# A change to a kernel

A Trainium2 kernel in Tile. Each change is traced through the code before it is run; then its result is given, and at the end why.

## The inputs

From the reference program:

~~~python
D_MODEL = 1024
BATCH = 1
SEQ = 512
DEPTH = 1
CTX_LEN = 256
GRID_W = 64
CHUNK = 64
EPS = 1e-6
GLA_HEADS = 4
GLA_DK = 64
GLA_DV = 128
GLA_INNER = GLA_HEADS * GLA_DV
GLA_RANK = 16
GLA_GATE_NORM = 16.0
SSD_HEADS = 8
SSD_P = 64
SSD_N = 64
SSD_GROUPS = 2
SSD_INNER = SSD_HEADS * SSD_P
SSD_CONV_DIM = SSD_INNER + 2 * SSD_GROUPS * SSD_N
CONV_K = 3
D_MIX = GLA_INNER + SSD_INNER
D_FF = -(-8 * D_MODEL // (3 * 256)) * 256
PROJ_SIZES = (GLA_HEADS * GLA_DK, GLA_HEADS * GLA_DK, GLA_INNER, GLA_INNER, 2 * GLA_RANK,
              SSD_INNER, SSD_CONV_DIM, 2 * SSD_HEADS)
D_IN_PROJ = sum(PROJ_SIZES)
PROJ_SPLITS = tuple(int(s) for s in np.cumsum(PROJ_SIZES)[:-1])
DEPTH_2 = 2
N_BRANCH = 4
BRANCH_WIDTH = 256
HEAD_DIM = 64
N_HEADS = BRANCH_WIDTH // HEAD_DIM
MLA_Q_RANK = 256
MLA_KV_RANK = 128
MLA_NOPE_DIM = 64
MLA_ROPE_DIM = 32
MLA_V_DIM = BRANCH_WIDTH // N_HEADS
ROPE_BASE = 10000.0
CONV_CH = BRANCH_WIDTH
CONV_WIDTH = 31
FORGET_BIAS_INIT = 3.0
TOP_K = 2
def setup_inputs(seed=0):
    out = dict(first_inputs(seed))
    for name, value in second_inputs(seed + 1).items():
        if name != "x":
            out[name + "_2"] = value
    return out
def setup_inputs(seed=0):
    import zlib
    import numpy as np
    out = dict(_drawn_inputs(seed))
    spreads = {}
    factors = {'conv_b': 4.02,
     'gla_bg_f': 2.769,
     'gla_bg_b': 2.969,
     'b_gate_2': 8.0,
     'b_forget_2': 56.232,
     'mla_q_norm_2': 8.0,
     'mla_kv_norm_2': 8.0,
     'conv_b_2': 6.546,
     'conv_ln_g_2': 7.291,
     'conv_ln_b_2': 8.0,
     'b_router_group_2': 4.623,
     'b_router_expert_2': 6.121}
    for name, (base, spread) in spreads.items():
        noise = np.random.default_rng([zlib.crc32(name.encode()), seed]).standard_normal(out[name].shape)
        drawn = base * np.exp(spread * noise) if base else spread * noise
        out[name] = jnp.asarray(drawn.astype(out[name].dtype))
    for name, factor in factors.items():
        out[name] = (out[name] * factor).astype(out[name].dtype)
    return out
~~~

## The kernel

This version passes the check below. Parts that the changes do not touch are left out, as marked.

~~~python
from contextlib import ExitStack, nullcontext
import numpy as np
import concourse.bass as bass
import concourse.tile as tile
from concourse import mybir
F32 = mybir.dt.float32
F32R = mybir.dt.float32r
BF = mybir.dt.bfloat16
I32 = mybir.dt.int32
AF = mybir.ActivationFunctionType
OP = mybir.AluOpType
AX = mybir.AxisListType.X
PSUM = bass.MemoryType.PSUM
DRAM = bass.MemoryType.DRAM
D = 1024
T = 512
TC = 256
TA = T + TC
NEG = -1.0e30
FF = 2816
NFT = FF // 128
# ... lines 22 to 27 stand in the diff
        self.parts = []
        self.n = 0
    def add(self, name, a):
        a = np.ascontiguousarray(a)
        self.at[name] = self.n
        self.parts.append(a)
        self.n += a.shape[-1]
def per_part(v):
    return np.asarray(v).reshape(-1, 128).T
def kpack(w):
    k, n = w.shape
# ... lines 39 to 41 left out
def pack(i):
    i = {k: np.asarray(v) for k, v in i.items()}
    a = {}
    a["x"] = i["x"].reshape(T, D)
    a["ctx"] = i["ctx"].reshape(TC, D)
    a["cT"] = np.ascontiguousarray(np.stack([per_part(i["c"][0]), per_part(i["c_ctx"])], axis=2))
    w = kpack(i["w_mod"][0]).reshape(128, 8, 24, 256).transpose(2, 0, 1, 3)
    a["wmod"] = np.ascontiguousarray(w).reshape(24, 128, 2048)
    wi = kpack(i["w_in"][0])
    q, k, v, r, lr, z, xbc, dt = np.split(wi, np.cumsum([256, 256, 512, 512, 32, 512, 768])[:7], axis=2)
    lrdt = np.concatenate([lr, dt], axis=2)
    units = [xbc[:, :, 0:256], xbc[:, :, 256:512], xbc[:, :, 512:768], lrdt, k, v[:, :, :256], v[:, :, 256:], q,
             r[:, :, :256], r[:, :, 256:], z[:, :, :256], z[:, :, 256:]]
    a["win"] = flat(units)
    wg = np.zeros((32, 512), np.float32)
# ... lines 57 to 64 left out
    wd = kpack(i["w_down"][0])
    a["wdn"] = flat([wd[:, 11 * s + k0:11 * s + k1, 512 * h:512 * h + 512]
                     for s in range(2) for h in range(2) for k0, k1 in ((0, 4), (4, 8), (8, 11))])
    C0, C1, C2 = consts()
    V = C1
# ... lines 70 to 79 left out
    V = C2
    for l in range(2):
        g = lambda n: i[n + "_2"][l]
        w = kpack(g("w_in"))
        cq, ckv, kr, sb, cv, fx, ff, gt = np.split(w, np.cumsum([256, 128, 32, 768, 512, 768, 4])[:7], axis=2)
        swp = lambda m: np.concatenate([m[..., 16:], m[..., :16]], axis=-1)
        units = [cq]
# ... lines 87 to 98 left out
        wb = [kpack(m) for m in g("w_branch")]
# ... lines 100 to 103 left out
        ge = np.concatenate([g("w_exp_gate").reshape(32, 8, 128, 256), g("w_exp_up").reshape(32, 8, 128, 256)], axis=3)
        a[f"weg{l}"] = np.ascontiguousarray(ge.transpose(0, 2, 1, 3)).reshape(32, 128, 4096)
        de = g("w_exp_down").reshape(32, 2, 128, 1024)
# ... lines 107 to 120 left out
    R = Cols()
# ... lines 122 to 131 left out
    a["rows"] = np.concatenate(R.parts)
    return a, (C0, C1, C2), R
def consts():
# ... lines 135 to 137 left out
    C0, C1, C2 = Cols(), Cols(), Cols()
    C0.add("ident", (r == c).astype(f))
    C0.add("ones", np.ones((128, 128), f))
    C0.add("mnb", np.where(r >= c, 0, NEG).astype(f))
    C1.add("trif", (r <= c).astype(f))
    C1.add("trib", (r >= c).astype(f))
    C1.add("mnf", np.where(r <= c, 0, NEG).astype(f))
    C1.add("mgl", ((r < c) + 2.0 * (r == c)).astype(f))
    s = np.zeros((128, 2), f)
    for g in range(4):
        s[32 * g, 0] = 1
        s[32 * g + 1, 1] = 1
    C1.add("sel", s)
    C1.add("selb", np.repeat(s[:, :1], 128, axis=1))
    C1.add("hm", np.stack([(p < 64), (p >= 64)], axis=1).astype(f))
# ... lines 153 to 159 stand in the diff
    C2.add("sgn", np.where(p % 32 < 16, -1.0, 1.0).reshape(128, 1).astype(f))
    return C0, C1, C2
class K:
    def __init__(self, tc, aps, out, C, R, dbg=None):
        self.tc, self.nc, self.i, self.out = tc, tc.nc, aps, out
        self.R, self.C, self.dbg = R, C, dbg
        self.ct = {}
        self.es = ExitStack()
        self.cst = self.es.enter_context(tc.tile_pool(name="cst", bufs=1))
        self.wraw = self.es.enter_context(tc.tile_pool(name="wraw", bufs=3))
        self.wsp = self.es.enter_context(tc.tile_pool(name="wsp", bufs=6))
        self.small = self.es.enter_context(tc.tile_pool(name="small", bufs=3))
        self.xp = self.es.enter_context(tc.tile_pool(name="xp", bufs=1, reuse_waits="tile"))
        self.consts(0, self.cst)
    def pair(self):
        return [self.xp.tile([128, 8, T], F32R, name=n) for n in ("xH", "xL")]
    def dump(self, name, ap):
        if self.dbg is not None and name in self.dbg:
            self.nc.gpsimd.dma_start(self.dbg[name], ap)
    def flat_ap(self, name, off, p, n):
        t = self.i[name]
        return bass.AP(tensor=t.tensor, offset=t.offset + off, ap=[[n, p], [1, n]])
    def load(self, name, off, n):
        R = self.wraw.tile([128, 2048], F32, name="R")
        self.last = self.nc.sync.dma_start(R[:, :n], self.flat_ap(name, off, 128, n))
        return R
    def row(self, name, off, n, p=128):
        t = self.i["rows"]
        return bass.AP(tensor=t.tensor, offset=t.offset + self.R.at[name] + off, ap=[[0, p], [1, n]])
# ... lines 189 to 196 left out
    def con(self, name, n=128):
        return self.vec(name, 0, n)
    def split(self, ap, n, lo=None):
        nc = self.nc
        H = self.wsp.tile([128, 512], F32R, name="H")
        L = self.wsp.tile([128, 512], F32R, name="L")
# ... lines 203 to 205 left out
    def mm3(self, out, aH, aL, bH, bL, first, last):
        mm = self.nc.tensor.matmul
        mm(out, aH, bH, start=first, stop=False)
        mm(out, aH, bL, start=False, stop=False)
        mm(out, aL, bH, start=False, stop=last)
    def held(self, R, kt, w, WH, WL, lo=None):
# ... lines 212 to 219 left out
    def halves(self, R, kt, w, lo=None):
        v = R[:, :kt * w].rearrange("p (k w) -> p k w", w=w)
        hk = 512 // w
        res = []
        for k0 in range(0, kt, hk):
            k1 = min(kt, k0 + hk)
            H, L = self.split(R[:, k0 * w:k1 * w], (k1 - k0) * w, lo and lo[k0 // hk])
            Hv, Lv = (t[:, :(k1 - k0) * w].rearrange("p (k w) -> p k w", w=w) for t in (H, L))
            res += [(Hv[:, k - k0], Lv[:, k - k0]) for k in range(k0, k1)]
        return res
    def o1(self, R, kt, w, cts, toks, alloc, evac, lo=None):
        self.o1_s(self.halves(R, kt, w, lo), kt, cts, toks, alloc, evac)
    def o1_s(self, ks, kt, cts, toks, alloc, evac):
        for ci, (c0, m) in enumerate(cts):
# ... lines 234 to 240 left out
    def o2a(self, R, kt, w, tts, alloc, evac, lo=None):
        self.o2a_s(self.halves(R, kt, w, lo), kt, tts, alloc, evac, 0, w)
    def o2a_s(self, ks, kt, tts, alloc, evac, c0, n):
        for (xH, xL), t, to in tts:
# ... lines 245 to 260 left out
        R = self.load(name, off, n * 512)
        for H, L in self.halves(R, n, 512):
# ... lines 263 to 269 left out
        for k, (H, L) in enumerate(ks, k0):
# ... lines 271 to 275 left out
        for _ in range(3):
# ... lines 277 to 282 left out
        for _ in range(3):
# ... lines 284 to 291 left out
        R = k.load("wmod", u * 128 * 2048, 2048)
        p = self.bank()
        Rv = R.rearrange("p (k w) -> p k w", w=256)
        for kt in range(8):
# ... lines 296 to 302 left out
        rows = []
# ... lines 304 to 334 left out
def block1_start(k):
    tc, nc = k.tc, k.nc
    V, A, G = nc.vector, nc.scalar, nc.gpsimd
    i = k.i
    xtp = k.xtp
    hH, hL = k.pair()
    cH = xtp.tile([128, 8, TC], F32R, name="cH")
    cL = xtp.tile([128, 8, TC], F32R, name="cL")
    with ExitStack() as es:
        P = lambda name, bufs, **kw: es.enter_context(tc.tile_pool(name=name, bufs=bufs, reuse_waits="tile", **kw))
        pp = P("pp", 2, space=PSUM)
        ps = P("ps", 2, space=PSUM)
        mp, m1 = P("mod", 2), P("mod1", 1)
# ... lines 348 to 357 left out
        def tokens(n):
            ts = ((0, 1), (2, 3), (4, 5), ())[n]
            for t in ts:
                nc.sync.dma_start(xin[t], (i["x"] if t < 4 else i["ctx"])[128 * (t % 4):128 * (t % 4) + 128])
            for t in ts:
                A.activation(junk, xin[t], AF.Square, accum_out=ss[:, t:t + 1])
            if ts:
                c = slice(ts[0], ts[1] + 1)
                V.tensor_scalar(ss[:, c], ss[:, c], 1.0 / D, 1e-6, op0=OP.mult, op1=OP.add)
                k.rsqrt(rst[:, c], ss[:, c], 2)
                A.activation(xin[ts[0]], xin[ts[0]], AF.Copy, scale=rst[:, ts[0]:ts[0] + 1])
                V.tensor_scalar(xin[ts[1]], xin[ts[1]], rst[:, ts[1]:ts[1] + 1], None, op0=OP.mult)
# ... lines 370 to 373 left out
        for kt in range(8):
            p = pp.tile([128, TA], F32, name="bk2", bufs=3)
            for t in range(6):
                nc.tensor.transpose(p[:, t * 128:t * 128 + 128], xin[t][:, kt * 128:kt * 128 + 128], k.con("ident"))
# ... lines 378 to 388 left out
def block1_mixer(k, hl, hc):
    tc, nc = k.tc, k.nc
    V, A, G = nc.vector, nc.scalar, nc.gpsimd
    mm = nc.tensor.matmul
    i = k.i
    ident = k.con("ident")
    with ExitStack() as es:
        P = lambda name, bufs, **kw: es.enter_context(tc.tile_pool(name=name, bufs=bufs, reuse_waits="tile", **kw))
# ... lines 397 to 401 left out
        off = 0
# ... lines 403 to 418 left out
        sm = lambda name, n=16: one.tile([128, 6, n], F32, name=name)
# ... lines 420 to 436 left out
            wg = ep.tile([32, 512], F32, name="wg")
# ... lines 438 to 443 left out
                xp = cvp.tile([128, 10, 66], F32, name="xp")
# ... lines 445 to 477 left out
                    q = pp.tile([128, TA], F32, name="tq", bufs=1)
# ... lines 479 to 571 left out
            rt = k.xtp.tile([128, 4, 512], F32, name="rt", tag="cH")
# ... lines 573 to 657 left out
        pv = rb()
# ... lines 659 to 663 left out
        rv = nc.values_load(fi[0:1, 0:1], min_val=0, max_val=8192)
        with tc.If(rv > 0):
            with tc.For_i(0, 128, 1) as it:
                ci = one.tile([128, 2, 2, 4], F32, name="ci")
# ... lines 668 to 695 left out
        k.xr = k.es.enter_context(tc.tile_pool(name="xrp", bufs=1, side="right", reuse_waits="tile")).tile([128, 4, D], F32, name="xr")
# ... lines 697 to 727 left out
            py = ps.tile([128, 512], F32, name="py", bufs=2)
# ... lines 729 to 802 left out
        for kt in range(8):
# ... lines 804 to 812 left out
                pw = [ps.tile([128, 512], F32, name="py", bufs=2), ps.tile([128, 512], F32, name="py", bufs=2),
                      md.bank(), ps.tile([128, 512], F32, name="psy")]
        off = k.o2b_part("wout", 0, 4, oH, oL, 0, pw, 0, 8)
    return oH, oL, pw, off
def block1_tail(k, oH, oL, pw, off):
    tc, nc = k.tc, k.nc
    V, A, G = nc.vector, nc.scalar, nc.gpsimd
    i = k.i
    xr = k.xr
    with ExitStack() as es:
        es.enter_context(k.mpool)
        P = lambda name, bufs, **kw: es.enter_context(tc.tile_pool(name=name, bufs=bufs, reuse_waits="tile", **kw))
        one, two = P("one", 1), P("two", 2)
        ident = k.con("ident")
# ... lines 827 to 829 left out
        def evac(half, first=True, last=True):
# ... lines 831 to 840 left out
            v, w, rs = (two.tile([128, 1], F32, name=n, bufs=4) for n in ("rv", "rw", "rr"))
# ... lines 842 to 852 left out
        off = k.o2b_part("wout", off, 4, oH, oL, 0, pw, 4, 8)
# ... lines 854 to 887 left out
        first = [k.load("wff", f * 128 * 2048, 2048) for f in range(2)]
        w0 = [k.xtp.tile([128, 8, 256], F32R, name=n) for n in ("cH", "cL")]
        first = [k.held(first[0], 8, 256, *w0), k.halves(first[1], 8, 256)]
# ... lines 891 to 900 left out
        off = 0
# ... lines 902 to 940 left out
        self.st = {}
# ... lines 942 to 945 left out
    def half(self, t, h):
        k = self.k
        if t not in self.st:
            self.st[t] = k.small.tile([128, 2, 6], F32, name="bst", bufs=4)
        k.nc.vector.bn_stats(self.st[t][:, h], k.xr[:, t, 512 * h:512 * h + 512])
    def finish(self, t):
        self.apply(t, *self.stats(t))
    def stats(self, t):
        k, nc = self.k, self.k.nc
        V, A, G = nc.vector, nc.scalar, nc.gpsimd
        small = lambda name, n=1: k.small.tile([128, n], F32, name=name, bufs=4)
        v, w, r, n = small("lnv"), small("lnw"), small("lnr"), small("lnn")
        st = self.st.pop(t)
# ... lines 959 to 976 left out
        V, A, G = nc.vector, nc.scalar, nc.gpsimd
# ... lines 978 to 985 left out
    V, A, G = nc.vector, nc.scalar, nc.gpsimd
# ... lines 987 to 990 left out
    for yd in k.yd:
# ... lines 992 to 995 left out
    G.dma_start(pi, bass.AP(tensor=t.tensor, offset=t.offset, ap=[[0, 128], [1, T]]))
# ... lines 997 to 999 left out
    V.tensor_scalar(n, n, 12582912.0, None, op0=OP.subtract)
# ... lines 1001 to 1006 left out
    lim = 3.1415925
# ... lines 1008 to 1011 left out
    V.tensor_scalar(n, a, float(np.pi), None, op0=OP.is_gt)
# ... lines 1013 to 1016 left out
    V.tensor_copy(k.oneb, k.con("ones"))
# ... lines 1018 to 1024 left out
        pv = p.rearrange("p (c t) -> p c t", c=4)
# ... lines 1026 to 1028 left out
def layer_mix(k, l):
    tc, nc = k.tc, k.nc
    V, A, G = nc.vector, nc.scalar, nc.gpsimd
    mm = nc.tensor.matmul
    i, xr = k.i, k.xr
    ident = k.con("ident")
    with ExitStack() as es:
        P = lambda name, bufs, **kw: es.enter_context(tc.tile_pool(name=name, bufs=bufs, reuse_waits="tile", **kw))
# ... lines 1037 to 1046 left out
        s1 = P("s1", 1)
        xH, xL = k.pair()
# ... lines 1049 to 1054 left out
        off = 0
# ... lines 1056 to 1073 left out
        gb = s1.tile([128, 2, 36], F32, name="gb")
# ... lines 1075 to 1088 left out
        hb = s1.tile([128, 32], F32, name="hb")
# ... lines 1090 to 1098 left out
        pick = s1.tile([128, 4], BF, name="pick")
# ... lines 1100 to 1115 left out
        for kt in range(8):
# ... lines 1117 to 1155 left out
        def qkv(v, lo=None):
# ... lines 1157 to 1172 left out
        A.activation(fa[fr], krf[fr], AF.Abs, bias=bfc)
        A.activation(fa[fr], fa[fr], AF.Exp, scale=-1.0)
        A.activation(fa[fr], fa[fr], AF.Ln, bias=1.0)
        V.tensor_scalar(fm[fr], krf[fr], bfc, 0.0, op0=OP.add, op1=OP.min)
        V.tensor_sub(fa[fr], fa[fr], fm[fr])
        G.memset(one[fr], 1.0)
        V.tensor_tensor_scan(fs[fr], one[fr], fa[fr], 0.0, op0=OP.mult, op1=OP.add)
# ... lines 1180 to 1185 left out
        R = k.load(f"mla{l}", 0, 1536)
        conv(8)
        qt, kt = k.big([4, 512]), k.big([4, 512])
# ... lines 1189 to 1232 left out
        pv = pbank()
# ... lines 1234 to 1240 left out
        pr = pbank()
# ... lines 1242 to 1342 left out
        for kt in range(8):
# ... lines 1344 to 1351 left out
        wt, rt = ptt(), ptt()
        wg = wt[:, :288].rearrange("p (k n) -> p k n", n=36)
# ... lines 1354 to 1358 left out
        def settle(t):
            pl = (pbank if t % 2 else obank)()
            for h in range(2):
# ... lines 1362 to 1364 left out
                xT = tgt()
# ... lines 1366 to 1385 left out
        for c in range(4):
            R = k.load(f"wo{l}", c * 128 * 2048, 2048)
            if c < 2:
                k.o2a(R, 8, 256, mt, bank, oev(c))
            elif c == 2:
                ks.append(k.held(R, 8, 256, k.big([8, 256], F32R), k.big([8, 256], F32R)))
            else:
                ks.append(k.halves(R, 8, 256))
        for t in range(4):
            for c in (2, 3):
                k.o2a_s(ks[c - 2], 8, mt[t:t + 1], bank, oev(c), 0, 256)
            if t:
                settle(t - 1)
        settle(3)
        k.dump(f"xm{l}", xr)
def layer_moe(k, l):
    tc, nc = k.tc, k.nc
    V, A, G = nc.vector, nc.scalar, nc.gpsimd
    mm = nc.tensor.matmul
# ... lines 1405 to 1439 stand in the diff
            V.scalar_tensor_tensor(oh, oh, -100.0, it[:, None, 0:n].to_broadcast([128, 4, n]), op0=OP.mult, op1=OP.add)
            mi = rt([4], "mi")
            V.tensor_reduce(mi, oh, axis=AX, op=OP.min)
            V.tensor_tensor(oh, oh, mi[:, :, None].to_broadcast([128, 4, n]), op=OP.is_equal)
        bc = lambda a, n: a[:, :, None].to_broadcast([128, 4, n])
        og, gm = rt([4, 4], "og"), rt([4], "gm")
# ... lines 1446 to 1452 stand in the diff
        m1, m2 = rt([4], "m1"), rt([4], "m2")
        M = [rt([4, 32], "M0"), rt([4, 32], "M1")]
        first(se, 32, M[0], m1)
        V.scalar_tensor_tensor(se, M[0], 2 * NEG, se, op0=OP.mult, op1=OP.add)
# ... lines 1457 to 1632 stand in the diff
        def combine(ST, y, ln=None):
            for t in range(4):
                for h in range(2):
                    p = gb()
                    for b in range(2):
                        mm(p, ST[:, 128 * t:128 * t + 128], y[:, b, h], start=b == 0, stop=b == 1)
                    x = xr[:, t, 512 * h:512 * h + 512]
                    if ln is None:
                        V.tensor_add(x, x, p)
                    else:
                        V.scalar_tensor_tensor(x, x, 0.0, p, op0=OP.add, op1=OP.add, accum_out=ln.sums(t, h))
                if ln:
# ... lines 1645 to 1662 stand in the diff
                n = nc.sync.dma_start(ya[:, j], yd[T * j + 128 * t:T * j + 128 * t + 128])
                for put in puts:
# ... lines 1665 to 1747 stand in the diff
def body(tc, aps, out, C, R, dbg=None):
    k = K(tc, aps, out, C, R, dbg)
    nc = k.nc
    with k.es:
        dp = k.es.enter_context(tc.tile_pool(name="dp", bufs=1, space=DRAM))
        k.xd = [dp.tile([T, D], F32, name=f"xd{l}") for l in range(2)]
        k.yd = [dp.tile([2 * T, D], F32, name=f"yd{l}") for l in range(2)]
        if aps.get("x1") is None:
            with tc.tile_pool(name="xtp", bufs=1) as k.xtp, tc.tile_pool(name="c1", bufs=1) as k.c1p:
# ... lines 1757 to 1759 left out
        else:
            k.xr = k.es.enter_context(tc.tile_pool(name="xrp", bufs=1, side="right", reuse_waits="tile")).tile([128, 4, D], F32, name="xr")
            nc.sync.dma_start(k.xr, aps["x1"].rearrange("(t p) d -> p t d", p=128))
        k.c2 = k.es.enter_context(tc.tile_pool(name="c2", bufs=1, reuse_waits="tile"))
        k.consts(2, k.c2)
        k.cos, k.sin = (k.c2.tile([128, T], F32, name=n) for n in ("cos", "sin"))
        k.strib, k.oneb = (k.c2.tile([128, 128], BF, name=n) for n in ("strib", "oneb"))
        bp = k.es.enter_context(tc.tile_pool(name="big", bufs=8, reuse_waits="tile"))
        k.big = lambda shape, dt=F32: bp.tile([128] + shape, dt, name="B", tag="B")
# ... lines 1769 to 1774 left out
    arrays, C, R = pack(inputs)
# ... lines 1776 to 1785 left out
~~~

## The check

Each version is built for the chip and then run in the instruction-level simulator with its race detector on. The run must end, and the outputs must be finite and agree with the reference within bounds. A version can fail by a data race, a semaphore race, a deadlock, NaN or inf, wrong values, a read of memory that it has not written, or a refusal by the build. The simulator fills memory that was never written with NaN and refuses most reads of bytes that still belong to an earlier tile. Tile gives a tile its slot at its first write; tiles of one tag take their slots in the order in which the code first writes them, while other ready work may be reordered; a deadlock over slots is found when the kernel is built.

## Change 1, to the kernel above

~~~diff
--- before.py
+++ after.py
@@ -22,6 +22,8 @@
 ORDER = (2, 0, 1, 3)
 ALPHA = 4.0 ** 0.25
 NP = (1, 1, 0, 0)
+NS = 4
+CAP = 96
 class Cols:
     def __init__(self):
         self.at = {}
@@ -153,7 +155,7 @@
     C2.add("strict", np.where(r > c, 0, NEG).astype(f))
     C2.add("stri", (r < c).astype(f))
     C2.add("iota", np.broadcast_to(np.arange(256), (128, 256)).astype(f))
-    C2.add("pid", r.astype(f))
+    C2.add("pid1", (r + 1).astype(f))
     C2.add("bnd", np.broadcast_to(128.0 * np.arange(9), (128, 9)).astype(f))
     inv = f(10000.0) ** (-np.arange(16, dtype=f) / f(16))
     C2.add("invf", inv[p % 16].reshape(128, 1).astype(f))
@@ -1405,35 +1407,53 @@
     i, xr = k.i, k.xr
     ident = k.con("ident")
     xd, yd = k.xd[l], k.yd[l]
-    units = 0
-    order = [(p, p + 16 * a) for p in range(16) for a in range(2)]
-    def raw(src, spare=False):
-        nonlocal units
-        n = units % 11
-        if spare:
-            n = 8
+    weg, wed = i[f"weg{l}"], i[f"wed{l}"]
+    ND = 32 - NS
+    NP2 = ND // 2
+    NB = NS + NP2
+    loads = 0
+    def bring(dst, src):
+        with tc.issue_after(k.last.ins) if loads < NS else nullcontext():
+            nc.sync.dma_start(dst, src)
+    def load(e):
+        nonlocal loads
+        if isinstance(e, int):
+            g, d = weg[e], wed[e]
         else:
-            units += 1
-        R = k.big([2048]) if n < 8 else k.wraw.tile([128, 2048], F32, name="R")
-        with tc.issue_after(k.last.ins) if units < 12 else nullcontext():
-            nc.sync.dma_start(R, src)
-        return R
+            de = bass.ds(e, 1)
+            g, d = weg[de].rearrange("o p n -> (o p) n"), wed[de].rearrange("o p n -> (o p) n")
+        n = loads % 5
+        if n < 3:
+            up = [k.big([4, 512]) for u in range(2)]
+        else:
+            t = k.xp.tile([128, 2, 4, 512], F32, name="XW", tag=("xH", "xL")[n - 3])
+            up = [t[:, u] for u in range(2)]
+        dn = k.big([4, 512]) if n > 2 else k.wraw.tile([128, 4, 512], F32, name="R")
+        for u in range(2):
+            bring(up[u], g[:, 2048 * u:2048 * u + 2048])
+        bring(dn, d)
+        loads += 1
+        return up, dn
     with ExitStack() as es:
         P = lambda name, bufs, **kw: es.enter_context(tc.tile_pool(name=name, bufs=bufs, reuse_waits="tile", **kw))
         s1 = P("m1", 1)
         pp = P("mps", 1, space=PSUM)
-        gb = lambda: pp.tile([128, 512], F32, name="gb", bufs=3)
-        db = lambda: pp.tile([128, 512], F32, name="db", bufs=4)
+        gb = lambda: pp.tile([128, 512], F32, name="gb", bufs=2)
+        db = lambda: pp.tile([128, 512], F32, name="db", bufs=3)
+        xb = lambda: pp.tile([128, 512], F32, name="xb", bufs=2)
         hb = lambda: pp.tile([128, 512], F32, name="hb")
-        XS = [k.xp.tile([128, 4, 2 * T], F32, name=f"XS{n}", tag=t) for n, t in enumerate(("xH", "xL"))]
+        half = lambda shape, tag, name, dt=F32: k.wsp.tile([128] + shape, dt, name=name, tag=tag)
         L = k.logits
         for t in range(4):
             nc.scalar.dma_start(xd[128 * t:128 * t + 128], xr[:, t])
         rt = lambda shape, name: s1.tile([128] + shape, F32, name=name)
         ep = P("ep", 2)
-        e0 = [ep.tile([128, 8, 128], F32R, name=n) for n in ("eH", "eL")]
+        xg = [rt([D], f"xg{n}") for n in range(3)]
+        for x in xg:
+            G.memset(x, 0.0)
         k.dump(f"L{l}", L)
         it = k.con("iota", 256)
+        W = [load(e) for e in range(2)]
         def first(vals, n, oh, mx):
             V.reduce_max(mx, vals, axis=AX)
             V.tensor_tensor(oh, vals, mx[:, :, None].to_broadcast([128, 4, n]), op=OP.is_ge)
@@ -1446,7 +1466,7 @@
         first(L[:, :, 0:4], 4, og, gm)
         gn = rt([4, 4], "gn")
         V.tensor_scalar(gn, og, -NEG, NEG, op0=OP.mult, op1=OP.add)
-        se = ep.tile([128, 4, 32], F32, name="se", tag="es")
+        se = rt([4, 32], "se")
         Mb = s1.tile([128, 4, 32], BF, name="Mb")
         V.tensor_tensor(se.rearrange("p t (g e) -> p t g e", e=8), L[:, :, 4:36].rearrange("p t (g e) -> p t g e", e=8),
                         gn[:, :, :, None].to_broadcast([128, 4, 4, 8]), op=OP.add)
@@ -1457,176 +1477,155 @@
         first(se, 32, M[1], m2)
         V.tensor_add(Mb, M[0], M[1])
         p = gb()
+        for t in range(4):
+            mm(p[:, 128:160], k.oneb, Mb[:, t], start=t == 0, stop=t == 3)
         mm(p[:, 0:128], k.strib, Mb.rearrange("p t e -> p (t e)"), start=True, stop=False)
         for t in range(3):
             mm(p[:, 32 * t + 32:128], k.oneb, Mb[:, t:t + 1].to_broadcast([128, 3 - t, 32]), start=False, stop=t == 2)
-        for t in range(4):
-            mm(p[:, 128:160], k.oneb, Mb[:, t], start=t == 0, stop=t == 3)
-        cnt, st, sw = rt([16, 2], "cnt"), rt([16, 2], "st"), rt([16], "sw")
-        wi = s1.tile([128, 16], I32, name="wi")
-        V.tensor_copy(cnt, p[:, 128:160].rearrange("p (a b) -> p b a", b=16))
-        cf, sf = (x.rearrange("p b a -> p (b a)") for x in (cnt, st))
-        V.tensor_tensor_scan(sf, k.con("ones", 32), cf, 0.0, op0=OP.mult, op1=OP.add)
-        V.tensor_sub(sf, sf, cf)
-        sp = st[:, :, 0]
-        rk, sj, wx = ([rt([4], f"{n}{j}") for j in range(2)] for n in ("rk", "sj", "wx"))
-        pos = rt([2, 4], "pos")
-        tm = [ep.tile([128, 4, 32], F32, name="tm", tag="hH") for j in range(2)]
-        v4 = lambda x: x.rearrange("p t (a b) -> p t a b", b=16)
-        pv = p[:, 0:128].rearrange("p (t a b) -> p t a b", a=2, b=16)
+        d = slice(NS, 32)
+        cnt, key, rank, sm = (rt([32], n) for n in ("cnt", "key", "rank", "sm"))
+        base, lim, blk = (rt([32], n) for n in ("base", "lim", "blk"))
+        V.tensor_copy(cnt, p[:, 128:160])
+        V.scalar_tensor_tensor(key, cnt, -32.0, it[:, 0:32], op0=OP.mult, op1=OP.add)
+        gt = rt([ND, ND], "gt")
+        V.tensor_tensor(gt, key[:, None, d].to_broadcast([128, ND, ND]), key[:, d, None].to_broadcast([128, ND, ND]), op=OP.is_lt)
+        G.memset(base[:, 0:NS], 0.0)
+        G.memset(lim[:, 0:NS], 128.0)
+        V.reduce_sum(rank[:, d], gt, axis=AX)
+        V.tensor_scalar(sm[:, d], rank[:, d], float(NP2), None, op0=OP.is_ge)
+        V.tensor_scalar(base[:, d], sm[:, d], float(CAP), None, op0=OP.mult)
+        V.tensor_scalar(lim[:, d], sm[:, d], float(128 - CAP), float(CAP), op0=OP.mult, op1=OP.add)
+        off, rhs = rt([4, 32], "off"), [rt([4, 64], "rhs0"), rt([4, 64], "rhs1")]
+        wx = [rt([4], "wx0"), rt([4], "wx1")]
+        all4 = lambda a: a[:, None, :].to_broadcast([128, 4, 32])
+        tm = [half([4, 32], "L", "tm") for j in range(2)]
+        V.tensor_tensor(off, p[:, 0:128].rearrange("p (t e) -> p t e", e=32), all4(base), op=OP.add)
+        V.tensor_tensor(se, off, all4(lim), op=OP.is_ge)
+        V.scalar_tensor_tensor(se, se, 1000.0, off, op0=OP.mult, op1=OP.add)
         for j in range(2):
+            V.tensor_tensor(tm[j], se, M[j], op=OP.mult)
+            V.reduce_sum(wx[j], tm[j], axis=AX)
+        tid = rt([4], "tid")
+        V.tensor_scalar(tid, it[:, 0:4], 128.0, k.con("pid1", 1), op0=OP.mult, op1=OP.add)
+        for j in range(2):
+            V.tensor_tensor(rhs[j][:, :, 0:32], M[j], bc(tid, 32), op=OP.mult)
             if j == 0:
-                V.tensor_tensor(v4(se), pv, st.rearrange("p b a -> p a b")[:, None].to_broadcast([128, 4, 2, 16]), op=OP.add)
-            V.tensor_tensor(tm[j], se, M[j], op=OP.mult)
-            V.reduce_sum(pos[:, j], tm[j], axis=AX)
-        tid = rt([4], "tid")
-        V.tensor_scalar(tid, it[:, 0:4], 128.0, k.con("pid", 1), op0=OP.mult, op1=OP.add)
-        p8 = pos.rearrange("p j t -> p (j t)")
-        ge, bl, sl = rt([8, 9], "ge"), s1.tile([128, 2, 4, 16], BF, name="bl"), rt([8], "sl")
-        V.tensor_tensor(ge, p8[:, :, None].to_broadcast([128, 8, 9]), k.con("bnd", 9)[:, None, :].to_broadcast([128, 8, 9]), op=OP.is_ge)
-        V.reduce_sum(sl, ge[:, :, 1:9], axis=AX)
-        V.scalar_tensor_tensor(sl, sl, -128.0, p8, op0=OP.mult, op1=OP.add)
-        V.tensor_sub(ge[:, :, 0:8], ge[:, :, 0:8], ge[:, :, 1:9])
+                V.tensor_scalar(tid, tid, float(T), None, op0=OP.add)
+        V.tensor_sub(m2, m2, m1)
+        A.activation(m2, m2, AF.Exp)
+        V.tensor_tensor(gn, L[:, :, 0:4], bc(gm, 4), op=OP.subtract)
+        A.activation(gn, gn, AF.Exp)
+        gp, wk = rt([4], "gp"), rt([4], "wk")
+        V.reduce_sum(gp, gn, axis=AX)
+        V.tensor_scalar(m1, m2, 1.0, None, op0=OP.add)
+        V.tensor_mul(m1, m1, gp)
+        V.reciprocal(wk, m1)
         for j in range(2):
-            V.tensor_scalar(bl[:, j, :, 0:8], ge[:, 4 * j:4 * j + 4, 0:8], k.con("pid", 1), None, op0=OP.mult)
-            V.tensor_tensor(bl[:, j, :, 8:16], ge[:, 4 * j:4 * j + 4, 0:8], bc(it[:, 0:4], 8), op=OP.mult)
-        q = hb()
-        for j in range(2):
-            R = ep.tile([128, 4, 128], BF, name="Rx", tag="ey")
-            for t in range(4):
-                n = 4 * j + t
-                V.tensor_scalar(R[:, t], it[:, 0:128], sl[:, n:n + 1], None, op0=OP.is_equal)
-                mm(q[:, 0:16], R[:, t], bl[:, j, t], start=n == 0, stop=n == 7)
-        xi, xf = s1.tile([128, 8], I32, name="xi"), rt([16], "xf")
-        V.tensor_copy(xf, q[:, 0:16])
-        known = V.scalar_tensor_tensor(xi, xf[:, 8:16], 128.0, xf[:, 0:8], op0=OP.mult, op1=OP.add)
-        for b in range(8):
-            x = ep.tile([128, D], F32, name="xg", tag=("ey", "eH", "eL")[b % 3])
-            G.indirect_dma_start(out=x, out_offset=None, in_=xd, in_offset=bass.IndirectOffsetOnAxis(ap=xi[:, b:b + 1], axis=0),
-                                 bounds_check=T - 1, oob_is_err=False)
-            for h in range(2):
-                p = db()
-                for c in range(4):
-                    kt = 4 * h + c
-                    nc.tensor.transpose(p[:, 128 * c:128 * c + 128], x[:, 128 * kt:128 * kt + 128], ident)
-                (A.copy if h else V.tensor_copy)(XS[h][:, :, 128 * b:128 * b + 128], p.rearrange("p (c t) -> p c t", c=4))
-        with tc.issue_after(known.ins):
-            for j in range(2):
-                V.tensor_tensor(v4(tm[j]), sp[:, None, None].to_broadcast([128, 4, 2, 16]), v4(M[j]), op=OP.mult)
-                V.reduce_sum(sj[j], tm[j], axis=AX)
-                V.tensor_sub(rk[j], pos[:, j], sj[j])
-        def window():
-            V.tensor_scalar(sw, sp, 2.0 * T - 128, None, op0=OP.min)
-            V.tensor_copy(wi, sw)
-        window()
-        wsj = rt([4], "wsj")
-        bad = rt([4], "bad")
-        def places():
-            for j in range(2):
-                V.tensor_scalar(wsj, sj[j], 2.0 * T - 128, None, op0=OP.min)
-                V.tensor_sub(wx[j], pos[:, j], wsj)
-                V.tensor_scalar(bad, rk[j], 0.0, None, op0=OP.is_lt)
-                V.scalar_tensor_tensor(bad, rk[j], 128.0, bad, op0=OP.is_ge, op1=OP.add)
-                V.scalar_tensor_tensor(wx[j], bad, 1000.0, wx[j], op0=OP.mult, op1=OP.add)
-        with tc.issue_after(known.ins):
-            V.tensor_scalar(tid, tid, 1.0, None, op0=OP.add)
-            V.tensor_sub(m2, m2, m1)
-            A.activation(m2, m2, AF.Exp)
-            V.tensor_tensor(gn, L[:, :, 0:4], bc(gm, 4), op=OP.subtract)
-            A.activation(gn, gn, AF.Exp)
-            gp = rt([4], "gp")
-            V.reduce_sum(gp, gn, axis=AX)
-            V.tensor_scalar(m1, m2, 1.0, None, op0=OP.add)
-            V.tensor_mul(m1, m1, gp)
-            wk = rt([4], "wk")
-            V.reciprocal(wk, m1)
-            rhs = [rt([4, 48], "rhs0"), rt([4, 48], "rhs1")]
-            for j in range(2):
-                V.tensor_tensor(rhs[j][:, :, 0:16], M[j][:, :, 0:16], M[j][:, :, 16:32], op=OP.add)
-                V.tensor_tensor(rhs[j][:, :, 0:16], rhs[j][:, :, 0:16], bc(tid, 16), op=OP.mult)
-                V.tensor_tensor(rhs[j][:, :, 16:48], M[j], bc(wk, 32), op=OP.mult)
-                if j == 0:
-                    V.tensor_scalar(tid, tid, float(T), None, op0=OP.add)
-                    V.tensor_mul(wk, wk, m2)
-        ix = s1.tile([128, 16], I32, name="ix")
-        tk = [rt([16], "tk0"), rt([16], "tk1")]
-        ws, z = rt([32], "ws"), rt([16], "z")
+            V.tensor_tensor(rhs[j][:, :, 32:64], M[j], bc(wk, 32), op=OP.mult)
+            if j == 0:
+                V.tensor_mul(wk, wk, m2)
         def table():
             q = hb()
             for n in range(8):
                 j, t = n // 4, n % 4
-                R = ep.tile([128, 128], F32, name="Rt", tag="hL")
+                R = half([128], "L", "Rt")
                 V.tensor_scalar(R, it[:, 0:128], wx[j][:, t:t + 1], None, op0=OP.is_equal)
-                mm(q[:, :48], R, rhs[j][:, t], start=n == 0, stop=n == 7)
+                mm(q[:, :64], R, rhs[j][:, t], start=n == 0, stop=n == 7)
             return q
-        def tokens(t, z, t0, t1):
+        def tokens(t, z, t0, t1, put, get):
             V.tensor_scalar(z, t, 0.0, 99999.0, op0=OP.is_equal, op1=OP.mult)
             V.scalar_tensor_tensor(t0, t, -1.0, z, op0=OP.add, op1=OP.add)
-            if t1 is tk[1]:
-                V.tensor_copy(ix, t0)
             V.tensor_scalar(z, t0, float(T), -float(T), op0=OP.is_ge, op1=OP.mult)
+            if put is not None:
+                V.tensor_copy(put, t0)
             V.tensor_add(t0, t0, z)
+            V.tensor_copy(get, t0)
             V.tensor_scalar(t1, t0, -256.0, None, op0=OP.add)
-        places()
         q = table()
-        V.tensor_copy(ws, q[:, 16:48])
-        tokens(q[:, 0:16], z, *tk)
-        k.dump(f"ws{l}", ws)
-        pn, ex, cx, bn = rt([16], "pn"), rt([16], "ex"), rt([16], "cx"), rt([16, 7], "bn")
+        V.tensor_scalar(blk[:, d], rank[:, d], -2.0, float(ND - 1), op0=OP.mult, op1=OP.add)
+        V.tensor_mul(blk[:, d], blk[:, d], sm[:, d])
+        V.tensor_add(blk[:, d], blk[:, d], rank[:, d])
+        wide = lambda a: a[:, None, :].to_broadcast([128, NP2, ND])
+        PD, tmp = rt([NP2, ND], "PD"), gt.rearrange("p a b -> p (a b)")[:, :NP2 * ND].rearrange("p (a b) -> p a b", b=ND)
+        V.tensor_tensor(PD, wide(blk[:, d]), it[:, 0:NP2, None].to_broadcast([128, NP2, ND]), op=OP.is_equal)
+        tq, tw, tz, t1 = (rt([NB], n) for n in ("tq", "tw", "tz", "t1"))
+        t0 = rt([NB], "t0")
+        V.tensor_copy(tq[:, 0:NS], q[:, 0:NS])
+        V.tensor_tensor(tmp, PD, wide(q[:, NS:32]), op=OP.mult)
+        V.reduce_sum(tq[:, NS:NB], tmp, axis=AX)
+        ix, xi = s1.tile([128, NB], I32, name="ix"), s1.tile([128, NB], I32, name="xi")
+        tokens(tq, tz, t0, t1, ix, xi)
+        def gather(x, idx):
+            G.indirect_dma_start(out=x, out_offset=None, in_=xd, in_offset=bass.IndirectOffsetOnAxis(ap=idx, axis=0),
+                                 bounds_check=T - 1, oob_is_err=False)
+        for b in range(3):
+            gather(xg[b], xi[:, b:b + 1])
+        V.tensor_copy(tw[:, 0:NS], q[:, 32:32 + NS])
+        V.tensor_tensor(tmp, PD, wide(q[:, 32 + NS:64]), op=OP.mult)
+        V.reduce_sum(tw[:, NS:NB], tmp, axis=AX)
+        who, ids = rt([2, ND], "who"), rt([NP2, 2], "ids")
+        idi = s1.tile([128, NP2, 2], I32, name="idi")
+        V.tensor_tensor(who[:, 1], it[:, d], sm[:, d], op=OP.mult)
+        V.tensor_tensor(who[:, 0], it[:, d], who[:, 1], op=OP.subtract)
+        for j in range(2):
+            V.tensor_tensor(tmp, PD, wide(who[:, j]), op=OP.mult)
+            V.reduce_sum(ids[:, :, j], tmp, axis=AX)
+        V.tensor_copy(idi, ids)
+        bn, ex, cx, cap = half([32, 4], "L", "bn"), rt([32], "ex"), rt([32], "cx"), rt([32], "cap")
         nx = s1.tile([128, 1], I32, name="nx")
-        V.tensor_add(pn, cnt[:, :, 0], cnt[:, :, 1])
-        V.tensor_tensor(bn, pn[:, :, None].to_broadcast([128, 16, 7]), k.con("bnd", 9)[:, None, 1:8].to_broadcast([128, 16, 7]), op=OP.is_gt)
+        V.tensor_tensor(cap, lim, base, op=OP.subtract)
+        V.tensor_tensor(key, cnt, cap, op=OP.subtract)
+        V.tensor_tensor(bn, key[:, :, None].to_broadcast([128, 32, 4]), k.con("bnd", 4)[:, None, :].to_broadcast([128, 32, 4]), op=OP.is_gt)
         V.reduce_sum(ex, bn, axis=AX)
-        V.tensor_tensor_scan(cx, k.con("ones", 16), ex, 0.0, op0=OP.mult, op1=OP.add)
-        V.tensor_copy(nx, cx[:, 15:16])
-        def at(ap):
-            E = mybir.EngineType
-            v = nc.values_load(ap, engines=(E.Activation, E.DVE, E.Pool), min_val=0, max_val=2 * T - 128,
-                               skip_runtime_bounds_check_because="bounded by the minimum taken above")
-            return bass.ds(v, 128)
-        def rows(w, e0=None):
-            eH, eL = e0 or [ep.tile([128, 8, 128], F32R, name=n) for n in ("eH", "eL")]
+        V.tensor_tensor_scan(cx, k.con("ones", 32), ex, 0.0, op0=OP.mult, op1=OP.add)
+        V.tensor_copy(nx, cx[:, 31:32])
+        def turned(x):
+            res = []
             for h in range(2):
-                s = slice(4 * h, 4 * h + 4)
-                A.copy(eH[:, s], XS[h][:, :, w])
-                (G if h else V).tensor_sub(eL[:, s], XS[h][:, :, w], eH[:, s])
-            return eH, eL
-        def up(wg, eH, eL, w, s, lo=(V, G, V, V)):
+                p = xb()
+                for c in range(4):
+                    s = slice(512 * h + 128 * c, 512 * h + 128 * c + 128)
+                    nc.tensor.transpose(p[:, 128 * c:128 * c + 128], x[:, s], ident)
+                xT = half([4, 128], "H", "xT")
+                (A.copy if h else V.tensor_copy)(xT, p.rearrange("p (c t) -> p c t", c=4))
+                res.append(xT)
+            return res
+        def spans(ws):
+            if len(ws) == 1:
+                return [(slice(0, 128), ws[0])]
+            return [(slice(0, 64), ws[0]), (slice(64, CAP), ws[0]), (slice(CAP, 128), ws[1])]
+        def up(ws, xT, w, s):
             pgu = gb()
-            for u in range(2):
-                for j, (H, L) in enumerate(k.halves(wg[u], 4, 512, (V, V, G, V) if u else lo)):
-                    kt = 4 * u + j
-                    k.mm3(pgu, eH[:, kt], eL[:, kt], H, L, kt == 0, kt == 7)
-            k.gone = A.activation(s, pgu[:, 0:256], AF.Silu)
-            V.scalar_tensor_tensor(s, s, w, pgu[:, 256:512], op0=OP.mult, op1=OP.mult)
+            for kt in range(8):
+                for r, (wu, _) in spans(ws):
+                    mm(pgu[r], xT[kt // 4][:, kt % 4, r], wu[kt // 4][:, kt % 4], start=kt == 0, stop=kt == 7)
+            A.activation(s, pgu[:, 0:256], AF.Silu)
+            k.gone = V.scalar_tensor_tensor(s, s, w, pgu[:, 256:512], op0=OP.mult, op1=OP.mult)
             return s
-        def down(h, wd, pd, first, last):
+        def down(ws, h, pd):
             p = hb()
             for c in range(2):
                 nc.tensor.transpose(p[:, 128 * c:128 * c + 128], h[:, 128 * c:128 * c + 128], ident)
-            hH = ep.tile([128, 2, 128], F32R, name="hH")
-            hL = ep.tile([128, 2, 128], F32R, name="hL")
-            pv = p[:, :256].rearrange("p (c t) -> p c t", c=2)
-            A.copy(hH, pv)
-            V.tensor_sub(hL, pv, hH)
-            for n, (H, L) in enumerate(k.halves(wd, 4, 512, (V, G, V, V))):
-                c = n % 2
-                k.mm3(pd[n // 2], hH[:, c], hL[:, c], H, L, first and c == 0, last and c == 1)
-        def scatter(pd, p):
+            hT = half([2, 128], "L", "hT")
+            A.copy(hT, p[:, :256].rearrange("p (c t) -> p c t", c=2))
+            for n in range(2):
+                for c in range(2):
+                    for r, (_, wd) in spans(ws):
+                        mm(pd[n][r], hT[:, c, r], wd[:, 2 * n + c], start=c == 0, stop=c == 1)
+        puts = []
+        def scatter(pd, b):
             y = ep.tile([128, D], F32, name="ey")
             A.copy(y[:, :512], pd[0])
             V.tensor_copy(y[:, 512:], pd[1])
-            n = G.indirect_dma_start(out=yd, out_offset=bass.IndirectOffsetOnAxis(ap=ix[:, p:p + 1], axis=0), in_=y,
+            n = G.indirect_dma_start(out=yd, out_offset=bass.IndirectOffsetOnAxis(ap=ix[:, b:b + 1], axis=0), in_=y,
                                      in_offset=None, bounds_check=2 * T - 1, oob_is_err=False)
             tc.declare_no_dep(n.ins, group=f"rows{l}", reason="distinct rows")
             tc.add_to_no_dep_group(f"rows{l}", n.ins)
             puts.append(n.ins.name)
-        def keep(pd, t0, t1, pool, tag):
-            y = k.big([2, 2, 512], F32R)
+        def keep(pd, t0, t1, y, ST):
             for h in range(2):
                 A.copy(y[:, 0, h], pd[h])
                 V.tensor_sub(y[:, 1, h], pd[h], y[:, 0, h])
-            ST = pool.tile([128, 512], F32R, name="ST", tag=tag)
             V.tensor_scalar(ST[:, 0:256], it, t0, None, op0=OP.is_equal)
             V.tensor_scalar(ST[:, 256:512], it, t1, None, op0=OP.is_equal)
             return ST, y
@@ -1645,18 +1644,6 @@
                     ln.finish(t)
                     if l == 1:
                         nc.sync.dma_start(k.out[128 * t:128 * t + 128], xr[:, t])
-        weg, wed = i[f"weg{l}"], i[f"wed{l}"]
-        puts = []
-        def load(e):
-            return [raw(weg[e][:, 2048 * u:2048 * u + 2048]) for u in range(2)] + [raw(wed[e])]
-        def finish(n, h, wd):
-            nonlocal pd
-            p, e = order[n]
-            if n % 2 == 0:
-                pd = [db(), db()]
-            down(h, wd, pd, n % 2 == 0, n % 2 == 1)
-            if n % 2 and n < 31:
-                scatter(pd, p)
         def readback(t):
             ya = k.big([2, D])
             for j in range(2):
@@ -1665,83 +1652,92 @@
                     tc.add_manual_dep(n.ins, put, mybir.DependencyInfo(mybir.DependencyClass.Sync, mybir.DependencyReason.DATA),
                                       reason="rows of every expert")
             return ya
-        later = pd = None
-        W = load(0)
-        for n, (p, e) in enumerate(order):
-            w, W = W, load(order[n + 1][1]) if n < 31 else None
-            if n == 30:
+        def who_is(ap):
+            return nc.values_load(ap, engines=(mybir.EngineType.SP,), min_val=0, max_val=31,
+                                  skip_runtime_bounds_check_because="an expert's number")
+        def weights(b):
+            if b < NS:
+                return [W[b] if b < 2 else load(b)]
+            return [load(who_is(idi[0:1, b - NS, j:j + 1])) for j in range(2)]
+        later, xT = None, [turned(xg[0])]
+        ws = weights(0)
+        for b in range(NB):
+            nxt = weights(b + 1) if b + 1 < NB else None
+            if b == NB - 1:
                 lgb = k.big([2, D])
                 nc.sync.dma_start(lgb[:, 0], k.row(f"ln2_g{l}", 0, D))
                 nc.sync.dma_start(lgb[:, 1], k.row(f"ln2_b{l}", 0, D))
-            if n == 0:
-                xe = rows(slice(0, 128), e0)
-            elif n % 2 == 0:
-                xe = rows(at(wi[0:1, p:p + 1]))
-            h = up(w[:2], *xe, ws[:, e:e + 1], ep.tile([128, 256], F32, name="es"), (V, G, V, V) if n else (G, G, G, G))
+            if b + 3 < NB:
+                gather(xg[b % 3], xi[:, b + 3:b + 4])
+            h = up(ws, xT.pop(), tw[:, b:b + 1], half([256], "L", "es"))
             if later:
-                finish(*later)
-            later = n, h, w[2]
-            if n == 30:
-                back = [readback(t) for t in range(4)]
-            if 4 <= n < 8:
+                pd = [db(), db()]
+                down(later[1], later[0], pd)
+                scatter(pd, b - 1)
+            if b + 1 < NB:
+                xT.append(turned(xg[(b + 1) % 3]))
+            later = h, ws
+            ws = nxt
+            if 2 <= b < 6:
                 with tc.issue_after(k.gone.ins):
-                    A.activation(xr[:, n - 4], xr[:, n - 4], AF.Copy, scale=ALPHA)
-        rv = nc.values_load(nx[0:1, 0:1], min_val=0, max_val=7)
+                    V.tensor_scalar(xr[:, b - 2], xr[:, b - 2], ALPHA, None, op0=OP.mult)
+        back = [readback(t) for t in range(4)]
+        rv = nc.values_load(nx[0:1, 0:1], min_val=0, max_val=40)
         with tc.If(rv > 0):
-            turn, oh, o2, c1 = rt([1], "turn"), rt([16], "oh"), rt([16], "o2"), rt([6], "c1")
-            ci = s1.tile([128, 2], I32, name="ci")
+            turn, oh, o2, c1 = rt([1], "turn"), rt([32], "oh"), rt([32], "o2"), rt([8], "c1")
+            ci, gi = s1.tile([128, 1], I32, name="ci"), s1.tile([128, 1], I32, name="gi")
+            bad, in_ = rt([4], "bad"), [rt([4], "in0"), rt([4], "in1")]
             V.tensor_scalar(turn, ex[:, 0:1], 0.0, None, op0=OP.mult)
+            V.tensor_tensor(off, off, all4(base), op=OP.subtract)
             def pick(o, a):
                 V.tensor_tensor(o2, oh, a, op=OP.mult)
                 V.reduce_sum(o, o2, axis=AX)
             with tc.For_i(0, rv, 1):
-                pr, b0, r0, r1 = (c1[:, n:n + 1] for n in range(4))
+                pr, r0, r1, tk, wa, t0_, t1_, zz = (c1[:, n:n + 1] for n in range(8))
                 V.tensor_scalar(oh, cx, turn, None, op0=OP.is_le)
                 V.reduce_sum(pr, oh, axis=AX)
-                pick(r0, ex)
+                V.tensor_scalar(oh, it[:, 0:32], pr, None, op0=OP.is_equal)
+                V.tensor_tensor(o2, cx, ex, op=OP.subtract)
+                V.tensor_tensor(o2, o2, oh, op=OP.mult)
+                V.reduce_sum(r0, o2, axis=AX)
                 V.tensor_sub(r0, turn, r0)
-                V.tensor_scalar(r0, r0, 128.0, 128.0, op0=OP.mult, op1=OP.add)
-                V.tensor_scalar(oh, it[:, 0:16], pr, None, op0=OP.is_equal)
-                pick(b0, sp)
-                pick(r1, pn)
-                V.tensor_add(r1, r1, b0)
-                V.tensor_add(r0, r0, b0)
-                V.tensor_scalar(b0, r0, 2.0 * T - 128, None, op0=OP.min)
-                V.tensor_copy(ci[:, 0:1], pr)
-                V.tensor_copy(ci[:, 1:2], b0)
+                pick(r1, cap)
+                V.scalar_tensor_tensor(r0, r0, 128.0, r1, op0=OP.mult, op1=OP.add)
+                V.tensor_copy(ci, pr)
                 V.tensor_scalar(turn, turn, 1.0, None, op0=OP.add)
                 for j in range(2):
-                    V.tensor_scalar(bad, pos[:, j], r0, 0.0, op0=OP.subtract, op1=OP.is_lt)
-                    V.tensor_scalar(rk[j], pos[:, j], r0, 128.0, op0=OP.subtract, op1=OP.is_ge)
-                    V.tensor_add(bad, bad, rk[j])
-                    V.tensor_scalar(rk[j], pos[:, j], r1, None, op0=OP.is_ge)
-                    V.tensor_add(bad, bad, rk[j])
-                    V.tensor_scalar(wx[j], pos[:, j], b0, None, op0=OP.subtract)
-                    V.scalar_tensor_tensor(wx[j], bad, 1000.0, wx[j], op0=OP.mult, op1=OP.add)
+                    V.tensor_tensor(se, M[j], all4(oh), op=OP.mult)
+                    V.reduce_sum(in_[j], se, axis=AX)
+                    V.tensor_tensor(se, se, off, op=OP.mult)
+                    V.reduce_sum(wx[j], se, axis=AX)
+                    V.tensor_scalar(wx[j], wx[j], r0, None, op0=OP.subtract)
+                    V.tensor_scalar(bad, wx[j], 0.0, None, op0=OP.is_lt)
+                    V.tensor_sub(bad, bad, in_[j])
+                    V.tensor_scalar(bad, bad, 1.0, 1000.0, op0=OP.add, op1=OP.mult)
+                    V.tensor_add(wx[j], wx[j], bad)
                 q = table()
-                tk1, wa, wb, t0, t1, zz = (rt([1], f"v{n}") for n in range(6))
-                for n, o in enumerate((tk1, wa, wb)):
-                    pick(o, q[:, 16 * n:16 * n + 16])
-                tokens(tk1, zz, t0, t1)
-                pe = nc.values_load(ci[0:1, 0:1], engines=(mybir.EngineType.SP,), min_val=0, max_val=15,
-                                    skip_runtime_bounds_check_because="a pair's number")
-                xe = rows(at(ci[0:1, 1:2]))
-                pe2 = None
-                pd2 = None
-                for a in range(2):
-                    de = bass.ds(pe + 16 * a, 1)
-                    wg = [raw(weg[de, :, 2048 * u:2048 * u + 2048].rearrange("o p n -> (o p) n"), True) for u in range(2)]
-                    wd = raw(wed[de].rearrange("o p n -> (o p) n"), True)
-                    h = up(wg, *xe, (wa, wb)[a], k.wsp.tile([128, 512], F32, name="hx", tag="L")[:, :256])
-                    if a == 0:
-                        pd2 = [gb(), gb()]
-                    down(h, wd, pd2, a == 0, a == 1)
-                combine(*keep(pd2, t0, t1, k.wsp, "H"))
+                pick(tk, q[:, 0:32])
+                pick(wa, q[:, 32:64])
+                tokens(tk, zz, t0_, t1_, None, gi)
+                gather(xg[0], gi)
+                pe = bass.ds(who_is(ci[0:1, 0:1]), 1)
+                g, dn = weg[pe].rearrange("o p n -> (o p) n"), wed[pe].rearrange("o p n -> (o p) n")
+                wu = []
+                for u in range(2):
+                    wu.append(k.wraw.tile([128, 4, 512], F32, name="R"))
+                    nc.sync.dma_start(wu[u], g[:, 2048 * u:2048 * u + 2048])
+                wd = k.wraw.tile([128, 4, 512], F32, name="R")
+                nc.sync.dma_start(wd, dn)
+                h = up([(wu, wd)], turned(xg[0]), wa, half([256], "L", "es"))
+                pd2 = [db(), db()]
+                down([(wu, wd)], h, pd2)
+                combine(*keep(pd2, t0_, t1_, k.big([2, 2, 512], F32R), half([512], "H", "ST", F32R)))
         for t in range(4):
             for j in range(2):
                 (G if j else V).tensor_add(xr[:, t], xr[:, t], back[t][:, j])
-        finish(*later)
-        kept = keep(pd, tk[0][:, 15:16], tk[1][:, 15:16], ep, "ey")
+        pd = [db(), db()]
+        down(later[1], later[0], pd)
+        kept = keep(pd, t0[:, NB - 1:NB], t1[:, NB - 1:NB], k.big([2, 2, 512], F32R), half([512], "H", "ST", F32R))
         ln = LN(k, [lgb[:, 0, :512], lgb[:, 0, 512:]], [lgb[:, 1, :512], lgb[:, 1, 512:]], (1, 1, 1, 1), k.wsp.tile([128, 512], F32, name="ljunk", tag="H"))
         combine(*kept, ln)
         k.dump(f"xo{l}", xr)
~~~

### Trace

1. The hunks in order.
   - Constants NS=4 and CAP=96 are added.
   - `pid` (r) becomes `pid1` (r+1) in C2.
   - `raw` gives way to `bring`/`load`, which rotate over big (8 slots), wraw (3) and xp tags xH/xL.
   - PSUM tags become gb 2, db 3, xb 2, hb 1. XS is dropped, xg0..2 are added and zeroed, and `W` holds two early loads.
   - `se` moves to m1.
   - Routing is rewritten: per-expert blocks, with 14 paired blocks split 96/32.
   - `up`/`down` use plain fp32 matmuls over row spans, and scatter/keep are altered.
   - The main loop runs 18 blocks with register-held expert numbers. The overflow loop and tail are rewritten.

2. PSUM banks: 2+3+2+1 = 8 tiles of [128,512] fp32, one 2 KiB bank each, which fills the eight banks exactly. The pool `mps` has bufs=1 and every tag except hb overrides it. This closes.

3. Are all uses of `pid` replaced? The removed lines hold `k.con("pid", 1)` three times; the new ones use `pid1` once. `tid` = 128·t + r + 1 matches the old tid after its removed +1. The second choice gets +512. `tokens` turns 0 into −1+99999 and otherwise gives id−1. For j=1, t0 in 512..1023 loses 512 for `get`, while `put` keeps it as the row of yd. An empty slot gives put=99998, out of bounds and skipped; get=99998−512=99486, also skipped. `xg` was zeroed, so a skipped row stays finite, with weight 0.

4. Bank flags in the count matmuls: the `oneb` group over p[:,128:160] now runs first with start at t=0 and stop at t=3. Then the strib group over 0:128 starts. Its start clears written-bits of the whole bank, but the count group is complete and data stays. The later non-start matmuls write 32t+32..128, set by strib. The result is sound.

5. Ranking: `key` = −32·cnt + e is distinct. gt[a,b] = key[b] < key[a], so rank counts experts with larger load. rank ≥ 14 is small. base=96 for small, lim=128; large: base 0, lim = 96. `tensor_scalar(lim, sm, 32, 96)` gives 128 or 96, as wanted. blk = rank for large, and for small rank + (27−2·rank) = 27−rank, in 0..13. Pairing is complete: each block has one of each.
   `off` = strict position + base; `se` adds 1000 when off ≥ lim. wx is the slot within the expert's block; table matches iota 0..127.

6. Table matmul: R [128 tokens, 128 slots] is lhsT, rhs[j][:,t] is [128,64], q[:64]. Columns 0:32 carry token ids up to 1024, in fp32, and 32:64 the weights. Each (slot, expert) has at most one token. A paired block sums the large expert's column, filled in slots 0..95, and the small's, filled in 96..127; the PD reduction adds disjoint entries. `wide(q[:, NS:32])` reads one PSUM operand beside PD in SBUF. `hb` has one slot, and q is read through tw before `down` rewrites it; Tile orders the release. The overflow call reuses hb likewise.

7. Rows: `spans` gives 0:64, 64:96, 96:128. Output partitions are start 0 width 64, start 64 width 32, start 96 width 32. The lhsT slice has K=128 and M=64 or 32; all column starts are multiples of 32. Written-bits are per quadrant, so start on each span clears only its quadrants. In `up`, kt=0 starts each span before kt=1 accumulates: disjoint quadrants. In `down`, pd[n] is a separate bank per n, with c innermost outside spans: disjoint quadrants again. The operands xT (F32), weights (F32) match in dtype; N=512 fits the bank.

8. Layout of weights: weg row is 4096 = 8 kt × 512 (gate 256, up 256); u halves give [4,512], kt = 4u+j. The old code reads it the same way through `halves(wg[u], 4, 512)`. wed's line is partly omitted, but the old code used n//2 as half and n%2 as c, and index 2n+c matches. `bring(up[u], g[...])`: the destination is [128,4,512] and the source [128,2048]. Does the DMA accept differing shapes? `dma_start` with unequal dim lists but equal element counts: the old code had R as [128,2048] against the same source, and `self.load` did too. Elsewhere, `k.xr` is matched by an explicit rearrange to p t d, and `xin[t]` by a [128, D] slice. The Trainium skill does not give a shape rule for the builder, only that each side is an access pattern with its own slowest dimension. Both sides are contiguous with outer dim 128, so the bytes fall right; whether equality is asserted is not shown.

9. Slots: load n%5 <3 takes two big and one wraw; n=3,4 take xH or xL and one big dn. Per five loads: 8 big, 3 wraw, one xH, one xL. So exactly five experts fit, each load needing slots of the same tags as the load five earlier. In block b two pairs are live (b−1 for `down`, b for `up`) plus b+1 being loaded: 2+2+2 = 6 experts > 5. Is that a deadlock?
   At step b, `weights(b+1)` is emitted, then up(b), then down(b−1). Load order is 4 singles, then pairs: block b≥4 has loads 4+2(b−4), +1. If slots pass on in the order of first writes, block b+1's second load takes the slots of the load five earlier, block b−1's second load. That needs down(b−1) to read wd first. Its DMA merely waits; down(b−1) depends on up(b−1), not on block b+1's load. No PE instruction between waits for those weights. The DMA queue SP runs in order: behind it is nothing down(b−1) requires, as scatter is on Pool. Values_load on SP reads idi, already written. The wait resolves.

10. Slots at the end: big takes lgb at b=17, then four readbacks, then kept's y. Load 31 (n=1) is the last, its loads are 0..31. Big allocations total per five 8: 6 full cycles 48, +4 = 52, then lgb 53rd, back 4, y 1. Block 17 (loads 30,31) occupies big 48..51; lgb 52, back 53–56, overflow y 57, final y in another. If slots pass on in that order, slot 48's holder is 8 allocations later: 56 is back[3], the first up tile of load 30, read by up(17), emitted before. Overflow y (57) waits load 30's second up, also read in up(17). The final y (58) replaces up of load 31, fine. lgb replaces 44, back to 49: all consumed by blocks ≤16, whose down is emitted before readback. lgb's slot 44 (load 27 or so, block 15) closes at down(15), emitted in step 16.

11. wraw in overflow: three tiles replaced wd of load 30, 31 and 27. Load 30 and 31 (n=0,1) have wd in wraw, and load 27 (n=2). Block 17's `down` runs in the tail, after the overflow If, reading `later[1]` = [load 30, load 31]. The last three wraw tiles in order are loads 27, 30, 31. Inside the If the loop writes three new R tiles, which take all three slots, including loads 30 and 31 whose last read, `down(later[1], ...)`, comes after the If in program order.

12. Does a line close that? The readers sit after the block, and an If is scheduled as a unit: instructions outside cannot interleave. So R tiles in the If wait for the release of load 30's wd, which depends on the tail `down`. That `down` uses pd, hT and h from `later`, none dependent on the If's weights, but could it run ahead of the If? It is other ready work; hb, db, and "L" tags are shared: `half([256],"L","es")`, Rt and pd2 in the If are first written before the tail's `pd` and hT in code order. Tag order therefore places the tail's db and hT tiles after the If's, while the If's R tiles wait for the tail.

13. The db tag: the tail's `pd` follows pd2 in order; the If's body must allocate first. The wraw tag: first R takes load 27's slot (block 15, read). The second requires load 30's wd, released after the tail `down`. A cycle: If needs the tail, the tail needs the If. Checking load counts: loads 0–3 blocks 0–3, blocks 4..17 take 28 loads, 4..31; block 17 is 30,31. 30%5=0 and 31%5=1, both n<3, so dn is wraw. The previous design spared this by `n = 8` with wraw and its own handling of the last expert (31·3 units), which does not carry over.

14. `h` in tag L: `later[0]` also lives in wsp L (6 slots) across the If. Within the If, the L allocations are eight Rt, es and hT, ten tiles over six slots, so the slot of `h` is demanded too while its reader stands after the If. The same cycle occurs independently.

15. Forecast: routing arithmetic, PSUM flags and row spans hold. The tail's `down` of the last block keeps two wraw slots and one L slot alive past an If that needs them, so the build should find a slot deadlock on every schedule.

Verdict before the run: it deadlocks (chance of passing: 6 in 100).

### Result

The version deadlocked.

~~~text
DeadlockException: Deadlock detected!
Tile Rt_12864 (needed by I-12809, BassTileConditionalBlock from kernel.py::1686) is waiting for a slot of tag 'L' of pool 'wsp' (bufs=6); only 1 of that tag's slots is held (by es_12730), but this control-flow block can't start until as many are free as its body uses.
If the tiles on a line above must be live at the same time, raise bufs= for their tag or give some of them another tag.
  line 1778, in kernel: with tile.TileContext(nc, schedule_with_timeline_sim=True) as tc:
~~~

## Trying a fix

Step 14 found it: `es_12730` is the last block's `h`, holding one of tag 'L''s 6 slots while the body's `Rt_12864` and its fellows need all six. Steps 11 and 12 give the wraw twin. Both need the last `down` and `keep` before the `If`; `db` cannot hold `pd` across it.

~~~diff
--- before.py
+++ after.py
@@ -1683,4 +1683,7 @@
                     V.tensor_scalar(xr[:, b - 2], xr[:, b - 2], ALPHA, None, op0=OP.mult)
         back = [readback(t) for t in range(4)]
+        pd = [db(), db()]
+        down(later[1], later[0], pd)
+        kept = keep(pd, t0[:, NB - 1:NB], t1[:, NB - 1:NB], k.big([2, 2, 512], F32R), half([512], "H", "ST", F32R))
         rv = nc.values_load(nx[0:1, 0:1], min_val=0, max_val=40)
         with tc.If(rv > 0):
@@ -1736,7 +1739,4 @@
             for j in range(2):
                 (G if j else V).tensor_add(xr[:, t], xr[:, t], back[t][:, j])
-        pd = [db(), db()]
-        down(later[1], later[0], pd)
-        kept = keep(pd, t0[:, NB - 1:NB], t1[:, NB - 1:NB], k.big([2, 2, 512], F32R), half([512], "H", "ST", F32R))
         ln = LN(k, [lgb[:, 0, :512], lgb[:, 0, 512:]], [lgb[:, 1, :512], lgb[:, 1, 512:]], (1, 1, 1, 1), k.wsp.tile([128, 512], F32, name="ljunk", tag="H"))
         combine(*kept, ln)
~~~

With `down` and `keep` moved, no tile of L, wraw or db outlives the last block into the `If`. Across it stay one H tile of six, where the body writes three, and six big tiles of eight (`lgb`, four of `back`, the kept `y`), where the body writes one. Those counts close. The remaining risk is a fault that the deadlock hid: register-held expert numbers, row spans in one bank, or a race in the rewritten overflow loop. Chance of passing: 73 in 100.

The patched version passed the check.

The pass confirms that ending the last block before the `If` removes the reported deadlock; the patched version was not run on a chip. It cures the fault. "Both need the last `down` and `keep` before the `If`" is too strong: storage that the body leaves free would also do. The wraw part was not tested alone. It gives up the chance for that `down` to run beside the `back` additions. No other place needs mending.

## Why change 1 failed

The message gives the deciding rule here: this control-flow block can't start until as many slots of tag 'L' are free as its body uses. Before the change nothing broke it. The last expert's three weight tiles fell on `units % 11` of 5, 6 and 7, so in `k.big`; its product lay in `ep`, while the body's own used `wsp`; and `pd` had `db` to itself, since `pd2` came from `gb`.

On a chip. The build stops while the instructions are being ordered, so no program exists and nothing reaches a chip.

The trace in hindsight. Steps 11 to 14 hold, and so does the trace's forecast; the message does not name the `wraw` cycle of steps 11 to 13.

Step 3, "three times": the removed lines hold `k.con("pid", 1)` twice.

Step 9, "block b−1's second load": block b+1's second load is 2b−1, and five earlier is 2b−6, block b−1's first load.

Step 10, "closes at down(15)": tile 44 is a gate/up tile of load 27, last read by `up` in block 15. "back to 49" is one too far: by the step's own count `back` replaces 45 to 48. "all consumed by blocks ≤16" fails for tile 48, load 30's, read in block 17.

Step 8's doubt over DMA shapes is settled: the patched version keeps those loads of `up` and `dn`, and it passed.

To carry over. Where a tile written before a Tile `If` is read after it, and a change moves that tile or the body's own tiles to another tag, count for each tag the slots the body uses against those held across the block by tiles that the body does not use, as `es_12730` here: the message shows that the block starts only when as many are left as its body uses.
